# A change to a kernel

A Trainium2 kernel in raw Bass for eight cores. Each change is traced through the code before it is run; then its result is given, and at the end why.

## The inputs

From the reference program:

~~~python
D_MODEL = 1024
BATCH = 2
SEQ = 8192
DEPTH = 1
GRID_W = 64
CTX_LEN = 256
HEAD_DIM = 64
N_Q_HEADS = 8
N_KV_HEADS = 2
GQA_GROUP = N_Q_HEADS // N_KV_HEADS
WINDOW = 128
BLOCK = 128
ROPE_BASE = 10000.0
ROPE_PAIRS = HEAD_DIM // 4
N_GMLP_GROUPS = 8
GMLP_GROUP_DIM = 64
GMLP_WIDTH = N_GMLP_GROUPS * GMLP_GROUP_DIM
CHUNK = 128
FFN_HIDDEN = ((8 * D_MODEL // 3 + 255) // 256) * 256
Q_W = N_Q_HEADS * HEAD_DIM
KV_W = N_KV_HEADS * HEAD_DIM
IN_SPLITS = (Q_W, Q_W + KV_W, Q_W + 2 * KV_W, Q_W + 2 * KV_W + GMLP_WIDTH,
             Q_W + 2 * KV_W + 2 * GMLP_WIDTH, Q_W + 2 * KV_W + 2 * GMLP_WIDTH + D_MODEL)
IN_W = Q_W + 2 * KV_W + 2 * GMLP_WIDTH + 2 * D_MODEL
LN_EPS = 1e-5
NEG_INF = -1e30
DEEPNORM_ALPHA = (2 * DEPTH) ** 0.25
DEEPNORM_BETA = (8 * DEPTH) ** -0.25
kernel_name = 'hybrid_window_gqa_gmlp_dit_block'
def setup_inputs(seed: int = 0) -> dict:
    key = jax.random.key(seed)
    ks = jax.random.split(key, 21)
    f32 = jnp.float32
    def nrm(k, shape, s):
        return jax.random.normal(k, shape, f32) * s
    return {
        'x': nrm(ks[0], (BATCH, SEQ, D_MODEL), 1.0),
        'c': nrm(ks[1], (BATCH, D_MODEL), 1.0),
        'ctx': nrm(ks[2], (BATCH, CTX_LEN, D_MODEL), 1.0),
        'c_ctx': nrm(ks[3], (D_MODEL,), 1.0),
        'w_ada': nrm(ks[4], (DEPTH, D_MODEL, 6 * D_MODEL), 0.5 * D_MODEL ** -0.5),
        'b_ada': nrm(ks[5], (DEPTH, 6 * D_MODEL), 0.02),
        'w_in': nrm(ks[6], (DEPTH, D_MODEL, IN_W), D_MODEL ** -0.5),
        'attn_sink': nrm(ks[7], (DEPTH, N_Q_HEADS), 0.5),
        'gmlp_ln_g': 1.0 + nrm(ks[8], (DEPTH, GMLP_WIDTH), 0.02),
        'gmlp_ln_b': nrm(ks[9], (DEPTH, GMLP_WIDTH), 0.02),
        'w_spatial': nrm(ks[10], (DEPTH, N_GMLP_GROUPS, CHUNK, CHUNK), CHUNK ** -0.5),
        'b_spatial': 1.0 + nrm(ks[11], (DEPTH, N_GMLP_GROUPS, CHUNK), 0.02),
        'w_branch_a': nrm(ks[12], (DEPTH, Q_W, D_MODEL), Q_W ** -0.5),
        'w_branch_b': nrm(ks[13], (DEPTH, GMLP_WIDTH, D_MODEL), GMLP_WIDTH ** -0.5),
        'w_out': nrm(ks[14], (DEPTH, D_MODEL, D_MODEL), DEEPNORM_BETA * D_MODEL ** -0.5),
        'ln1_g': 1.0 + nrm(ks[15], (DEPTH, D_MODEL), 0.02),
        'ln1_b': nrm(ks[16], (DEPTH, D_MODEL), 0.02),
        'w_ffn_in': nrm(ks[17], (DEPTH, D_MODEL, 2 * FFN_HIDDEN), D_MODEL ** -0.5),
        'w_ffn_out': nrm(ks[18], (DEPTH, FFN_HIDDEN, D_MODEL), DEEPNORM_BETA * FFN_HIDDEN ** -0.5),
        'ln2_g': 1.0 + nrm(ks[19], (DEPTH, D_MODEL), 0.02),
        'ln2_b': nrm(ks[20], (DEPTH, D_MODEL), 0.02),
    }
~~~

## The kernel

This version passes the check below. Parts that the changes do not touch are left out, as marked.

~~~python
import numpy as np
from contextlib import ExitStack
import concourse.bass as bass
import concourse.mybir as mybir
from concourse.bass_utils import run_bass_kernel_spmd
F32 = mybir.dt.float32
BF16 = mybir.dt.bfloat16
AF = mybir.ActivationFunctionType
ALU = mybir.AluOpType
NCORES = 8
D = 1024
T = 2048
NT = 16
NTG = 4
TH = 2304
CTX = 256
FFH = 2816
NR = 11
NEARLY = 7
ALPHA = 2.0 ** 0.25
EPS = 1e-5
SEQ = 8192
EXPSET = ('exp',)
GELUSET = ('gelu',)
SILUSET = ('silu',)
TANHSET = ('exp', 'gelu', 'silu')
class Tile:
    def __init__(self, spots):
        self.spots = spots
        self.spot = None
        self.givers = 0
        self.left = 0
        self.gave = []
def flat(ops):
    out = []
    stack = [ops]
    while stack:
        a = stack.pop()
        if a is None:
            continue
        if isinstance(a, Op):
            out.append(a)
        else:
            stack.extend(a)
    return out
class Op:
    def __init__(self, eng, prio, cost, fn, after, behind, takes, gives, tab, key, nbytes):
        self.eng, self.prio, self.cost, self.fn = eng, prio, cost, fn
        self.takes, self.gives, self.tab, self.key, self.nbytes = takes, gives, tab, key, nbytes
        self.after = flat(after)
        self.behind = flat(behind)
        self.next = []
        self.open = 0
        self.done = None
        self.tick = None
        self.num = 0
        self.swap = 4.0
class Plan:
    ENG = ('pe', 'act', 'dve', 'pool', 'sp')
    LAG = {'pe': 0.24, 'act': 0.10, 'dve': 0.10, 'pool': 1.2, 'sp': 0.1}
    SLACK = {'pe': 0.12, 'act': 0.15, 'dve': 0.15, 'pool': 0.2, 'sp': 0.05}
    def __init__(self):
        self.ops = []
        self.q = {e: [] for e in self.ENG}
        self.seq = []
    def op(self, eng, prio, cost, fn, after=(), behind=(), takes=(), gives=(), tab=None):
        o = Op(eng, prio, cost, fn, after, behind, list(takes), list(gives), tab, None, 0)
        for t in o.gives:
            t.givers += 1
        o.num = len(self.ops)
        self.ops.append(o)
        return o
    def dma(self, eng, prio, kb, fn, key, after=(), behind=(), takes=(), gives=()):
        o = Op(eng, prio, 0.06 if eng == 'sp' else 0.9, fn, after, behind, list(takes), list(gives), None, key, kb * 1024)
        for t in o.gives:
            t.givers += 1
        o.num = len(self.ops)
        self.ops.append(o)
        return o
    def arrange(self):
        unit_free = {}
        unit_of = {}
        now = {e: 0.0 for e in self.ENG}
        ready = {e: [] for e in self.ENG}
        table = [None]
        flights = {'pool': [], 'sp': []}
        def share(now_):
            at = {'pool': 0, 'sp': 0}
            rest = {e: flights[e][0][1].nbytes if flights[e] else 0 for e in flights}
            t = 0.0
            while any(at[e] < len(flights[e]) for e in flights):
                live = [e for e in flights if at[e] < len(flights[e]) and flights[e][at[e]][0] <= t]
                coming = [flights[e][at[e]][0] for e in flights if at[e] < len(flights[e]) and flights[e][at[e]][0] > t]
                if not live:
                    t = min(coming)
                    continue
                rate = 320e3 if len(live) == 1 else 150e3
                step = min([rest[e] / rate for e in live] + [c - t for c in coming])
                t += step
                for e in live:
                    rest[e] -= step * rate
                    if rest[e] < 1.0:
                        o = flights[e][at[e]][1]
                        if o.done is None or o.done > now_:
                            o.done = t + 1.2
                        at[e] += 1
                        rest[e] = flights[e][at[e]][1].nbytes if at[e] < len(flights[e]) else 0
        for o in self.ops:
            o.open = len(o.after) + len(o.behind)
            for a in o.after + o.behind:
                a.next.append(o)
            for t in o.takes:
                t.left = t.givers
        for o in self.ops:
            if o.open == 0:
                ready[o.eng].append(o)
        def spot_for(t, busy):
            best = None
            for s in t.spots:
                if any(unit_of.get(u) is not None or u in busy for u in s):
                    continue
                at = max([unit_free.get(u, (0.0, ()))[0] for u in s])
                if best is None or at < best[0]:
                    best = (at, s)
            return best
        def estimate(o):
            at = now[o.eng]
            for a in o.after:
                at = max(at, a.done + (0.02 if a.eng == o.eng and a.key is None and o.eng == 'pe' else self.LAG[a.eng] if a.key is None else 0.1))
            busy = set()
            spots = []
            for t in o.takes:
                b = spot_for(t, busy)
                if b is None:
                    return None
                at = max(at, b[0])
                busy.update(b[1])
                spots.append(b[1])
            return at, spots
        left = len(self.ops)
        while left:
            best = None
            for e in self.ENG:
                cand = []
                for o in ready[e]:
                    r = estimate(o)
                    if r is None:
                        continue
                    at, spots = r
                    if o.tab is not None and table[0] not in o.tab:
                        at += o.swap
                    cand.append((at, o, spots))
                if not cand:
                    continue
                lo = min(c[0] for c in cand) + self.SLACK[e]
                c = min((c for c in cand if c[0] <= lo), key=lambda c: (c[1].prio, c[1].num))
                if best is None or c[0] < best[0]:
                    best = c
            if best is None:
                raise RuntimeError('stuck')
            at, o, spots = best
            e = o.eng
            if o.tab is not None and table[0] not in o.tab:
                at += 1.3 - o.swap
                table[0] = o.tab[0]
            ready[e].remove(o)
            for t, s in zip(o.takes, spots):
                t.spot = s
                for u in s:
                    for g in unit_free.get(u, (0.0, ()))[1]:
                        if g not in o.after:
                            o.after.append(g)
                    unit_of[u] = t
            now[e] = at + o.cost
            if o.key is not None:
                flights[e].append((at + (3.8 if e == 'pool' else 1.8), o))
                share(at)
            else:
                o.done = at + o.cost
            o.start = at
            for t in o.gives:
                t.left -= 1
                t.gave.append(o)
                if t.left == 0:
                    when = max(g.done + (self.LAG[g.eng] if g.key is None else 0.1) for g in t.gave)
                    for u in t.spot:
                        unit_of[u] = None
                        unit_free[u] = (when, tuple(t.gave))
            self.q[e].append(o)
            self.seq.append(o)
            left -= 1
            for n in o.next:
                n.open -= 1
                if n.open == 0:
                    ready[n.eng].append(n)
        self.span = max(o.done for o in self.ops)
    def emit(self, nc, es):
        awaited = set()
        for e in self.ENG:
            for o in self.q[e]:
                for a in o.after:
                    awaited.add(a)
        count = {}
        for e in self.ENG:
            for o in self.q[e]:
                if o.key is not None:
                    k = 'd_' + (o.key if isinstance(o.key, str) else o.key())
                    count[k] = count.get(k, 0) + 16
                    o.tick = (k, count[k])
                elif o in awaited:
                    k = 's_' + e
                    count[k] = count.get(k, 0) + 1
                    o.tick = (k, count[k])
        sems = {k: es.enter_context(nc.semaphore(k)) for k in count}
        known = {e: {} for e in self.ENG}
        waits = {}
        for o in self.seq:
            k = known[o.eng]
            ws = []
            for a in sorted(o.after, key=lambda a: -a.done):
                if a.eng == o.eng == 'pe':
                    continue
# ... lines 223 to 239 left out
        for e in self.ENG:
            def body(engine, e=e):
                for o in self.q[e]:
                    for s, n in waits[o]:
                        engine.wait_ge(sems[s], n)
                    ins = o.fn(engine)
                    if o.tick is not None:
                        ins.then_inc(sems[o.tick[0]], 16 if o.key is not None else 1)
                if e == 'sp':
                    for k, n in sorted(final.items()):
                        engine.wait_ge(sems[k], n)
            reg[e](body)
def layout():
    L = {}
    at = 0
    def put(name, n):
        nonlocal at
        L[name] = at
        at += (n + 31) // 32 * 32
    put('ident', 256); put('identf', 512); put('masks', 1024)
    put('esink', 32); put('esk', 32); put('modc', 384); put('badac', 384); put('sc', 32); put('cvec', 64)
    put('epsv', 32); put('neghalf', 32)
    put('stt', 12 * 64); put('mv', 12 * 32); put('dens', 4 * 64)
    put('bsbc', 2048); put('wst', 2048)
    at = (at + 63) // 64 * 64
    put('h', 32768)
    put('qg', 32768)
    put('vn', 16384)
    put('kT', 4608); put('vaug', 4768); put('kcT', 512); put('vcaug', 544)
    put('pt', 10240); put('sbt', 4096); put('yatm', 2048)
    assert at - L['kT'] >= 16384 + 8192 + 2048
    put('u', 0)
    L['end'] = L['u'] + 92 * 1024
    assert L['end'] <= 207 * 1024, L['end']
    return L
def build_nc():
    nc = bass.Bass("TRN2", target_bir_lowering=False)
    es = ExitStack()
    P = Plan()
    L = layout()
    def din(name, shape):
        return nc.dram_tensor(name, list(shape), F32, kind="ExternalInput").ap()
# ... lines 282 to 303 left out
    out_d = nc.dram_tensor("out", [T, D], F32, kind="ExternalOutput").ap()
    arena = es.enter_context(nc.sbuf_tensor("arena", [128, 207 * 512], BF16))
    psum = es.enter_context(nc.psum_tensor("psum", [128, 4096], F32))
    def V(off, dt, *shape):
        n = int(np.prod(shape))
        a = arena[:, off // 2: off // 2 + n * (2 if dt == F32 else 1)]
        if dt == F32:
            a = a.bitcast(F32)
        if len(shape) == 2:
            a = a.rearrange('p (a b) -> p a b', a=shape[0])
        elif len(shape) == 3:
            a = a.rearrange('p (a b c) -> p a b c', a=shape[0], b=shape[1])
        return a
    def bank(t):
        b = t.spot[0][1]
        return psum[:, b * 512: b * 512 + 512 * len(t.spot)]
    def bankb(t):
        return bank(t).bitcast(BF16)
    def banks(*bs):
        return Tile([(('ps', b),) for b in bs])
    def pairs(*bs):
        return Tile([(('ps', b), ('ps', b + 1)) for b in bs])
    def slot(name, *ids):
        return Tile([((name, i),) for i in ids])
    def sid(t):
        return t.spot[0][1]
    U0 = L['u']
    KB = 1024
# ... lines 332 to 351 left out
    wst = V(L['wst'], BF16, 8, 128)
    hT = V(L['h'], BF16, 8, T)
    qg = [(V(L['qg'] + 8 * KB * g, BF16, 4, 512), V(L['qg'] + 8 * KB * g + 4 * KB, BF16, 4, 512)) for g in range(NTG)]
    vn = V(L['vn'], BF16, NT, 512)
# ... lines 356 to 374 left out
    def act_cost(n, ptrs=0):
        return 0.19 + 0.093 * ptrs + n / 1200.0
    lane = {'pool': [], 'sp': []}
    def queue(eng, prio, kb, fn, key, after=(), takes=(), apart=False):
        o = P.dma(eng, prio, kb, fn, key, after=after, behind=[] if apart else lane[eng][-1:], takes=takes)
        if not apart:
            lane[eng].append(o)
        return o
    def load(eng, prio, kb, dst, src, key, **kw):
        if eng == 'pool':
            return queue('pool', prio, kb, lambda e: e.dma_start(out=dst, in_=src, max_dma_last_dim=4096), key, **kw)
        return queue('sp', prio, kb, lambda e: e.dma_start(out=dst, in_=src), key, **kw)
    ld_cvec = load('sp', 0.0, 8, cvec, cvec_d, 'cvec')
    ld_badac = load('sp', 0.1, 48, badac.rearrange('p a b c -> p (a b c)'), badac_d, 'badac')
# ... lines 389 to 392 left out
    op_sc = P.op('act', 0.0, 0.3, lambda e: e.activation(out=sc, in_=cvec, func=AF.Silu), after=[ld_cvec], tab=SILUSET)
    modc_ready = {}
    ada_last = []
    def ada(n, kinds, prio, spots, after=(), psb=(4, 5), apart=False):
# ... lines 397 to 400 left out
        ps = banks(*psb)
        def mm(e):
            wb = V(o_a4[sid(w)], BF16, 8, 256)
            b = bank(ps)
            for i in range(2):
                for k in range(8):
                    ins = e.matmul(b[:, 2 * i:2 * i + 2], lhsT=wb[:, k, i * 128:(i + 1) * 128], rhs=sc[:, k:16:8],
                                   start=(k == 0), stop=(k == 7))
            return ins
# ... lines 410 to 413 left out
        else:
            pick = lambda v: v[:, ka:ka + 2, ca, :]
        modc_ready[kinds[0]] = modc_ready[kinds[1]] = P.op('dve', prio - 40, 0.2, lambda e: e.tensor_tensor(
            out=pick(modc), in0=bank(ps)[:, 0:4].rearrange('p (a b) -> p a b', a=2), in1=pick(badac), op=ALU.add),
            after=[m, plus_one], gives=[ps])
# ... lines 419 to 421 left out
    def stat(prio, srcs, n, after, eps, halves=False):
        w = len(srcs)
        st = Tile([tuple(('st', i + x) for x in range(w)) for i in range(0, 12, w)])
        m = 6 * n // 512
        b = []
        for i, src in enumerate(srcs):
            def f(e, hs, i=i, src=src):
                for h in hs:
                    ins = e.bn_stats(out=stt[:, sid(st) + i, 6 * h:6 * h + 6], in_=src()[:, 512 * h:512 * h + 512])
                return ins
            if halves:
                a = []
                for h in range(2):
                    a.append(P.op('dve', prio, 0.66, lambda e, f=f, h=h: f(e, [h]), after=[after[i][h]], behind=a,
                                  takes=[st] if h == 0 else []))
            else:
                a = P.op('dve', prio, 0.66 * n / 512, lambda e, f=f: f(e, range(n // 512)), after=after[i], takes=[st] if i == 0 else [])
            b.append(P.op('dve', prio - 40, 0.21, lambda e, i=i: e.bn_aggr(
                out=mv[:, sid(st) + i, 0:2], in_=stt[:, sid(st) + i, 0:m]), after=[a]))
        v = P.op('dve', prio - 40, 0.17, lambda e: e.tensor_scalar(
            out=mv[:, sid(st):sid(st) + w, 4], in0=mv[:, sid(st):sid(st) + w, 1], scalar1=eps, scalar2=None, op0=ALU.add), after=b)
        r = P.op('pool', prio - 40, 0.75, lambda e: e.tensor_tensor(
            out=mv[:, sid(st):sid(st) + w, 2], in0=mv[:, sid(st):sid(st) + w, 4], in1=neghalf[:, 0:w], op=ALU.pow),
            after=[v, ms_nh])
        mean_ready[r] = b
        return r, st
    def mean_of(st, i=0):
        return mv[:, sid(st) + i, 0:1]
    def rstd_of(st, i=0):
        return mv[:, sid(st) + i, 2:3]
    def minus_of(st, i=0):
        return mv[:, sid(st) + i, 3:4]
    def minus(st, prio, r, w=1):
        return P.op('dve', prio, 0.17, lambda e: e.scalar_tensor_tensor(
            out=mv[:, sid(st):sid(st) + w, 3], in0=mv[:, sid(st):sid(st) + w, 0], scalar=-1.0,
            in1=mv[:, sid(st):sid(st) + w, 2], op0=ALU.mult, op1=ALU.mult), after=[r])
    xn_of = {}
    xn_last = [None]
    t_h = {}
    def norm_pair(name, i0, srcs, prio, engs, after=(), room=(0, 1, 2, 3)):
        xs, xvs, lds = [], [], []
        for i in range(2):
            x = slot('xr', *room)
            lds.append(queue('sp', prio, 512, lambda e, x=x, i=i: e.dma_start(out=V(o_xr[sid(x)], F32, 1024), in_=srcs[i]),
                             'x_%s_%d' % (name, i0 + i), after=after, takes=[x]))
            xs.append(x)
            xvs.append(lambda x=x: V(o_xr[sid(x)], F32, 1024))
        r, st = stat(prio, xvs, 1024, [[ld] for ld in lds], EPS)
        m = minus(st, prio, r, 2) if 'act' in engs else None
        for i in range(2):
            xb = slot('xnb', 0, 1, 2, 3)
            xbv = lambda xb=xb: V(o_xnb[sid(xb)], BF16, 1024)
            order = [xn_last[0]]
            if engs[i] != 'act':
                n = P.op(engs[i], prio, 0.83 if engs[i] == 'dve' else 4.0, lambda e, i=i, xbv=xbv: e.tensor_scalar(
                    out=xbv(), in0=xvs[i](), scalar1=mean_of(st, i), scalar2=rstd_of(st, i), op0=ALU.subtract, op1=ALU.mult),
                    after=[r], behind=order, takes=[xb], gives=[xs[i], st])
            else:
                n = P.op('act', prio, 1.24, lambda e, i=i, xbv=xbv: e.activation(
                    out=xbv(), in_=xvs[i](), func=AF.Identity, scale=rstd_of(st, i), bias=minus_of(st, i)),
                    after=[m], behind=order, takes=[xb], gives=[xs[i], st])
            xn_of['%s_%d' % (name, i0 + i)] = (n, xb, [])
            xn_last[0] = n
        return lds
    def turn(names, prio, c2, put, psb=(4, 5)):
        ps = banks(*psb)
        def f(e):
            b = bankb(ps)
            for ci in range(2):
                for i, nm in enumerate(names):
                    xb = V(o_xnb[sid(xn_of[nm][1])], BF16, 1024)
                    c = 2 * c2 + ci
                    ins = e.transpose(b[:, ci * 512 + i * 128: ci * 512 + (i + 1) * 128], xb[:, c * 128:(c + 1) * 128], ident)
            return ins
        tr = P.op('pe', prio, 0.5, f, after=[xn_of[n][0] for n in names] + [ld_ident], takes=[ps],
                  gives=[xn_of[n][1] for n in names])
        for nm in names:
            xn_of[nm][2].append(tr)
        put(ps, tr)
    def modulate_out(e, eng, dst, src, ks, kb, c, which):
        if eng == 'act':
            return e.activation(out=dst, in_=src, func=AF.Identity, scale=modc[:, ks, c, which:which + 1],
                                bias=modc[:, kb, c, which:which + 1])
        return e.tensor_scalar(out=dst, in0=src, scalar1=modc[:, ks, c, which:which + 1],
                               scalar2=modc[:, kb, c, which:which + 1], op0=ALU.mult, op1=ALU.add)
    t_hal, t_hc = {}, {}
    tr_last = []
    alternate = lambda n: ['dve' if (c + 1) * n // 8 > c * n // 8 else 'act' for c in range(8)]
    HALEV = alternate(4)
    HEV = {1: alternate(4), 2: alternate(4), 3: alternate(4)}
    for i in (0, 2):
        norm_pair('0', i, [xh[(i + x + 1) * 128:(i + x + 2) * 128, :] for x in range(2)], 0.2 + i * 0.1, ('dve', 'dve'))
    raw0 = {}
    for c2 in range(4):
        def put0(ps, tr, c2=c2):
            for ci in range(2):
                c = 2 * c2 + ci
                raw0[c] = P.op('act', 1.0 + c * 0.1, 0.55, lambda e, ci=ci, c=c: e.activation(
                    out=hT[:, c, 0:512], in_=bankb(ps)[:, ci * 512:(ci + 1) * 512], func=AF.Copy), after=[tr], gives=[ps])
        turn(['0_%d' % i for i in range(4)], 1.0 + c2 * 0.1, c2, put0, (4, 5, 6, 7))
    ada_ld = []
    for c in range(8):
        ada_ld.append(ada(c, [(0, c), (1, c)], 0.5 + c, range(8), psb=(0, 1, 2, 3)))
        t_h[(0, c)] = P.op('dve', 1.5 + c, 0.41, lambda e, c=c: modulate_out(
            e, 'dve', hT[:, c, 0:512], hT[:, c, 0:512], 1, 0, c, 0), after=[raw0[c], modc_ready[(0, c)], modc_ready[(1, c)]])
    ld_wq = [load('pool', 11 + p, 512, wq[:, 2 * p:2 * p + 2].rearrange('p a b -> p (a b)'), wq_d[p], 'wq%d' % p) for p in range(4)]
    ld_wkv = [load('pool', 16 + 0.1 * p, 512, wkv[:, 4 * p:4 * p + 4].rearrange('p a b -> p (a b)'), wkv_d[p], 'wkv%d' % p) for p in range(2)]
    ld_wu = [load('pool', 18 + m, 512, wu[:, m].rearrange('p a b -> p (a b)'), wu_d[m], 'wu%d' % m) for m in range(4)]
    ms_v = P.op('pool', 5, 0.3, lambda e: e.memset(vaug[:, :, :, 64:66], 1.0))
    ms_vc = P.op('pool', 5, 0.2, lambda e: e.memset(vcaug[:, :, :, 64:66], 1.0))
    def norm_group(name, srcs, prio, after, engs=('act', 'act'), room=(0, 1, 2, 3)):
        lds = []
        for i in (0, 2):
            lds += norm_pair(name, i, srcs[i:i + 2], prio + 0.1 * i, engs, after, room)
        tds = []
        for i in range(4):
            n, xb, turned_by = xn_of['%s_%d' % (name, i)]
            if name != 'hal':
                dst = lambda i=i: hT[:, :, int(name) * 512 + i * 128: int(name) * 512 + (i + 1) * 128]
            else:
                dst = lambda i=i: (hal if i < 2 else hcT)[:, :, i % 2 * 128:(i % 2 + 1) * 128]
            td = P.dma('sp', prio + 0.5, 256, lambda e, xb=xb, dst=dst: e.dma_start_transpose(
                out=dst(), in_=V(o_xnb[sid(xb)], BF16, 1024)), lambda xb=xb: 'xnb%d' % sid(xb), after=[n], gives=[xb])
            tr_last.append(td)
            turned_by.append(td)
            tds.append(td)
        for c in range(8):
            need = [modc_ready[(kd, c)] for kd in (0, 1)]
            if name == 'hal':
                eng = HALEV[c]
                cost = 0.58 if eng == 'act' else 0.3
                t_hal[c] = P.op(eng, prio + 0.6, cost, lambda e, c=c, eng=eng: modulate_out(
                    e, eng, hal[:, c, :], hal[:, c, :], 1, 0, c, 0), after=tds[:2] + need)
                t_hc[c] = P.op(eng, prio + 0.6, cost, lambda e, c=c, eng=eng: modulate_out(
                    e, eng, hcT[:, c, :], hcT[:, c, :], 1, 0, c, 1), after=tds[2:] + need)
            else:
                g = int(name)
                eng = HEV[g][c]
                cost = 0.82 if eng == 'act' else 0.55
                t_h[(g, c)] = P.op(eng, prio + 0.6, cost, lambda e, c=c, eng=eng, g=g: modulate_out(
                    e, eng, hT[:, c, g * 512:(g + 1) * 512], hT[:, c, g * 512:(g + 1) * 512], 1, 0, c, 0),
                    after=tds + need)
        return lds
    norm_group('1', [xh[(5 + i) * 128:(6 + i) * 128, :] for i in range(4)], 20, [], ('dve', 'act'), (4, 5, 6, 0, 1, 2, 3))
    ld_rope = queue('sp', 14, 576, lambda e: e.dma_start(out=rope.rearrange('p a b -> p (a b)'), in_=rope_d), 'rope', after=[ada_ld[5]])
    ld_esink = load('sp', 17, 4, esink, esink_d, 'esink')
    op_esk = P.op('act', 60, 0.2, lambda e: e.activation(out=esk, in_=esink, func=AF.Exp), after=[ld_esink], tab=EXPSET)
    ld_identf = load('sp', 17, 64, identf, ident_d, 'identf')
    ld_gl = load('sp', 16.5, 512, V(U0 + 44 * KB, F32, 1024), gl_d, 'gl', after=[ld_wu[1]])
    norm_group('2', [xh[(9 + i) * 128:(10 + i) * 128, :] for i in range(4)], 29, [ld_wu[3]], ('act', 'act'))
    norm_group('hal', [xh[0:128, :], xh[17 * 128:18 * 128, :], ctxb[0:128, :], ctxb[128:256, :]], 30, [ld_wu[3]], ('act', 'act'))
    ld_bsbc = load('sp', 17, 256, bsbc, bsbc_d, 'bsbc')
    ld_wvb = queue('pool', 16, 2048, lambda e: e.dma_start(
        out=wvb.rearrange('p a b -> p (a b)'), in_=wvb_d, max_dma_last_dim=4096), 'wvb', after=[])
    ld_wst = load('pool', 22.1, 512, wst.rearrange('p a b -> p (a b)'), wst_d, 'wst')
    ld_masks = load('pool', 22, 256, masks.rearrange('p a b -> p (a b)'), masks_d, 'masks')
    ZPOOL = 0
    MASKPE = 0
    PU = (0, 1, 2, 3)
    t_q, t_k, t_gu, t_v, t_vc, t_vn = {}, {}, {}, {}, {}, {}
    wq_done, wkv_done, wu_done, wvb_done, rope_done = [], [], [], [], []
    gelus = {g: [] for g in range(NTG)}
    hal_done, rt_done, raw_done, gv_done = [], [], [], []
    qk_mm = []
    def rotate(prio, after, srcs, nt, heads, t0, step, gives, dst, wait):
        n = nt * heads * 64
        rt = slot('rt', 0, 1)
        def rot(h):
            v = V(o_mg + 4 * KB * sid(rt) + 2 * KB * h, F32, n)
            return v.rearrange('p (t x d) -> p t x d', t=nt, d=32)
        def table(h):
            v = rope[:, t0:t0 + step * (nt - 1) + 1:step, 32 * h:32 * h + 32]
            return v.unsqueeze(2).to_broadcast([128, nt, 2 * heads, 32])
        a = P.op('dve', prio - 40, n / 512.0 * 0.55 + 0.14, lambda e: e.tensor_tensor(
            out=rot(0), in0=srcs(), in1=table(0), op=ALU.mult), after=after + [ld_rope], takes=[rt])
        b = P.op('dve', prio - 40, n / 512.0 * 0.55 + 0.14, lambda e: e.tensor_tensor(
            out=rot(1), in0=srcs(), in1=table(1), op=ALU.mult), after=[a], gives=gives)
        rope_done.append(b)
        qr = slot('qr', 0, 1)
        res = lambda: V(o_sg + 6 * KB + KB * sid(qr), BF16, n).rearrange('p (x h d) -> p x h d', h=2, d=32)
        half = lambda v, h: v.rearrange('p t (x h) d -> p (t x) h d', h=2)[:, :, h]
        sums = []
        for h, op in ((0, ALU.subtract), (1, ALU.add)):
            sums.append(P.op('pool', prio - 40, n / 1024.0 * 1.3 + 0.2, lambda e, h=h, op=op: e.tensor_tensor(
                out=res()[:, :, h], in0=half(rot(0), h), in1=half(rot(1), 1 - h), op=op), after=[a, b], behind=list(sums),
                takes=[qr] if h == 0 else [], gives=[rt]))
        rt_done.extend(sums)
        td = P.dma('sp', prio - 40, n / 4, lambda e: e.dma_start_transpose(out=dst, in_=V(o_sg + 6 * KB + KB * sid(qr), BF16, n)),
                   lambda: 'qr%d' % sid(qr), after=sums + [wait], gives=[qr])
        raw_done.append(td)
        return td
    def hg(g):
        return lambda k: hT[:, k, g * 512:(g + 1) * 512]
    def hneed(g):
        return [t_h[(g, c)] for c in range(8)]
    def kv_out(prio, ps, after, nt, t0, step, dst, ms):
        src = lambda: bank(ps)[:, 0:256 * nt].rearrange('p (t y) -> p t y', t=nt)
        tv = P.op('act', prio - 40, act_cost(128 * nt), lambda e: e.activation(
            out=vaug[:, t0:t0 + step * (nt - 1) + 1:step, :, 0:64],
            in_=src()[:, :, 128:256].rearrange('p t (a b) -> p t a b', a=2), func=AF.Copy), after=after + [ms], gives=[ps])
        tk = rotate(prio, after + [tv], lambda: src()[:, :, 0:128].rearrange('p t (x d) -> p t x d', d=32), nt, 2, t0, step, [ps], dst, None)
        for i in range(nt):
            t_v[t0 + step * i] = tv
        return tk
    def proj_qk(g, prio, busy=()):
        ps = pairs(4, 6) if g == 0 else pairs(0, 2)
        def f(e):
            for i in range(4):
                for k in range(8):
                    ins = e.matmul(bank(ps)[:, i * 256:(i + 1) * 256], lhsT=hT[:, k, (4 * g + i) * 128:(4 * g + i + 1) * 128],
                                   rhs=wkv[:, k], start=(k == 0), stop=(k == 7))
            return ins
        last = [P.op('pe', prio, 3.46, f, after=hneed(g) + ld_wkv, takes=[ps])]
        wkv_done.extend(last)
        qk_mm.append(last[0])
        t_k[g] = kv_out(prio, ps, last, 4, 4 * g + 1, 1, kT[:, 128 + g * 512: 640 + g * 512].rearrange('p (a b) -> p a b', a=4), ms_v)
        qs = [banks(*PU) for i in range(4)]
        mm = {}
        for p in range(4 if g == 0 else 1):
            ks = range(2 * p, 2 * p + 2) if g == 0 else range(8)
            for i in range(4):
                def f(e, i=i, ks=ks):
                    for k in ks:
                        ins = e.matmul(bank(qs[i]), lhsT=hT[:, k, (4 * g + i) * 128:(4 * g + i + 1) * 128],
                                       rhs=wq[:, k], start=(k == 0), stop=(k == 7))
                    return ins
                mm[i] = P.op('pe', prio + 0.5 + 0.5 * i, 0.217 * len(ks), f, after=[t_h[(g, k)] for k in ks] +
                             [ld_wq[k // 2] for k in ks] + [mm.get(i)], takes=[qs[i]] if p == 0 else [])
        for i in range(4):
# ... lines 651 to 654 left out
    def proj_u(g, prio, busy=()):
        for m in range(4):
            pu = banks(*PU)
            def f(e, m=m, pu=pu):
                for k in range(8):
                    ins = e.matmul(bank(pu), lhsT=wu[:, m, k], rhs=hT[:, k, g * 512:(g + 1) * 512], start=(k == 0), stop=(k == 7))
                return ins
            mm = P.op('pe', prio + m, 1.73, f, after=hneed(g) + [ld_wu[m]], takes=[pu])
# ... lines 663 to 667 left out
    def proj_v(g, prio, busy=()):
        for i in range(4):
            j = 4 * g + i
            pb = banks(*PU)
            def f(e, j=j, pb=pb):
                for k in range(8):
                    ins = e.matmul(bank(pb), lhsT=hT[:, k, j * 128:(j + 1) * 128], rhs=wvb[:, k], start=(k == 0), stop=(k == 7))
                return ins
            mm = P.op('pe', prio + i, 1.73, f, after=hneed(g) + [ld_wvb], takes=[pb])
# ... lines 677 to 682 left out
            me = 'dve' if i % 2 == 0 else 'pool'
            if me == 'dve' or not ZPOOL:
                mi = minus(st, prio + i - 20, r)
                z = P.op('act', prio + i - 20, 0.82, lambda e, st=st, gvs=gvs: e.activation(
# ... lines 687 to 700 left out
    def fh(e):
        for i in range(2):
            for k in range(8):
                ins = e.matmul(bank(ph)[:, i * 256:(i + 1) * 256], lhsT=hal[:, k, i * 128:(i + 1) * 128], rhs=wkv[:, k],
                               start=(k == 0), stop=(k == 7))
        return ins
# ... lines 707 to 709 left out
    def fkc(e):
        for k in range(8):
            ins = e.matmul(bank(pc)[:, 0:256], lhsT=wkv[:, k, 0:128], rhs=hcT[:, k, :], start=(k == 0), stop=(k == 7))
        return ins
# ... lines 714 to 716 left out
    def fvc(e):
        for i in range(2):
            for k in range(8):
                ins = e.matmul(bank(pvc)[:, i * 128:(i + 1) * 128], lhsT=hcT[:, k, i * 128:(i + 1) * 128], rhs=wkv[:, k, 128:256],
                               start=(k == 0), stop=(k == 7))
        return ins
# ... lines 723 to 725 left out
        after=[mvc, ms_vc], gives=[pvc])
# ... lines 727 to 730 left out
    c1 = P.op('dve', 58, 0.5, lambda e: e.tensor_copy(out=gl2(0), in_=glb), after=[ld_gl], takes=[gh])
    c2 = P.op('dve', 58, 0.75, lambda e: e.tensor_tensor(out=gl2(1), in0=glb, in1=gl2(0), op=ALU.subtract), after=[c1])
    pg = banks(*PU)
    def fgl(e):
        for c in range(4):
            for gi in range(2):
                for h in range(2):
                    x = (2 * c + gi) * 64
                    ins = e.matmul(bank(pg)[gi * 64:(gi + 1) * 64, c * 128:(c + 1) * 128],
                                   lhsT=gl2(h)[:, x:x + 64], rhs=wst[:, 2 * c + gi, :], start=(h == 0), stop=(h == 1))
        return ins
    m1 = P.op('pe', 58, 0.7, fgl, after=[c1, c2, ld_wst, ld_bsbc], takes=[pg], gives=[gh])
    t_bs = P.op('dve', 58, 0.69, lambda e: e.tensor_tensor(out=bsbc, in0=bank(pg), in1=bsbc, op=ALU.add),
                after=[m1, ld_bsbc], gives=[pg])
    glb_done = [c2]
    shut = V(U0 + 46 * KB, BF16, 4, 128)
    t_shut = P.op('dve', 58.5, 0.4, lambda e: e.tensor_scalar(
        out=shut, in0=masks, scalar1=-1.0, scalar2=1e30, op0=ALU.add, op1=ALU.mult), after=[ld_masks, c2])
    shut_done = []
    proj_qk(1, 62)
    ld_x3 = norm_group('3', [xh[(13 + i) * 128:(14 + i) * 128, :] for i in range(4)], 64, [ld_wu[1]], ('act', 'act'), room=(7, 8, 0, 1, 2, 3))
    turned = [t_h[(g, c)] for g in (2, 3) for c in range(8)]
    for n in range(4):
        ada(8 + n, [(2, 2 * n), (2, 2 * n + 1)], 30 + n, (0, 1), after=[ld_x3[1]])
    def spread(kind, half, prio, psb, dst, after):
        ps = banks(*psb)
        def f(e):
            for i in range(4):
                c = half * 4 + i
                ins = e.matmul(bank(ps)[:, i * 128:(i + 1) * 128],
                               lhsT=modc[:, kind, c, 0:1].to_broadcast([128, 128]), rhs=identf, start=True, stop=True)
            return ins
        m = P.op('pe', prio, 1.0, f, after=[modc_ready[(kind, half * 4 + i)] for i in range(4)] + [ld_identf],
                 behind=after, takes=[ps])
        return P.op('dve', prio, 0.66, lambda e: e.tensor_copy(out=dst[:, half * 512:(half + 1) * 512], in_=bank(ps)),
                    after=[m, after], gives=[ps])
# ... lines 767 to 793 left out
    def attend(j, prio, S, X, pts):
# ... lines 795 to 798 left out
        ready_p, pt_of = {}, {}
        for n, (kd, s) in enumerate(order):
            i = j + s
            if kd == 'w':
                ks = kT[:, i * 128:(i + 1) * 128]
                if i == 0:
# ... lines 805 to 815 left out
            mi = None
            if kd == 'w' and s != 1:
                mi = (0 if j == 0 else 1) if s == 0 else (3 if j == NT - 1 else 2)
            ex = []
            for kv in ((0,), (1,)) if j < 4 else ((0, 1),):
                sp = banks(*S) if j < 4 else pairs(*S)
                def f(e, sp=sp, ks=ks, kv=kv, mi=mi if j < MASKPE else None):
                    b = bank(sp)
                    for i, x in enumerate(kv):
                        ins = e.matmul(b[:, i * 512:(i + 1) * 512], lhsT=ks[x * 64:(x + 1) * 64, :],
                                       rhs=qv[x * 64:(x + 1) * 64, :, jt * 128:(jt + 1) * 128], start=True, stop=mi is None)
                        if mi is not None:
                            ins = e.matmul(b[:, i * 512:(i + 1) * 512], lhsT=ident,
                                           rhs=shut[:, mi:mi + 1, :].to_broadcast([128, 4, 128]), start=False, stop=True)
                    return ins
                mm = P.op('pe', prio + n * 0.1, 0.42 if mi is not None and j < MASKPE else 0.2 * len(kv), f, after=need + tile_q(j) + ([t_shut] if mi is not None and j < MASKPE else []),
                          behind=[s_last, gelus[(1, 2, 3)[min(j // 2, 2)]]], takes=[sp])
                s_last = mm
                x = P.op('act', prio + n * 0.1, 1.03 if len(kv) == 2 else 0.62, lambda e, ptv=ptv, sp=sp, kv=kv: e.activation(
                    out=ptv()[:, 4 * kv[0]:4 * kv[0] + 4 * len(kv)].rearrange('p a b -> p (a b)'), in_=bank(sp), func=AF.Exp, scale=0.125),
                    after=[mm, hal_done if j < 4 else xn_free], behind=list(ex), takes=[pt] if kv[0] == 0 else [], gives=[sp], tab=EXPSET)
                x.swap = 0.0 if j in (0, 2, 4) and n == 0 else 4.0
                ex.append(x)
            exps.append(mm)
            if mi is not None and j < MASKPE:
                shut_done.append(mm)
            elif mi is not None:
                me = 'dve' if s == 2 and j >= 4 else 'pool'
                ex = P.op(me, prio + n * 0.1, 1.1 if me == 'dve' else 2.2, lambda e, ptv=ptv, mi=mi: e.tensor_tensor(
                    out=ptv(), in0=ptv(), in1=masks[:, mi:mi + 1, :].to_broadcast([128, 8, 128]), op=ALU.mult),
# ... lines 846 to 853 left out
        for kv in range(2):
            ob = banks(*X)
            def f(e, kv=kv, ob=ob):
                b = bank(ob).rearrange('p (a b) -> p a b', a=4)
                for h in range(4):
                    for x, n in enumerate(pv_order):
                        kd, s = order[n]
                        pt = pt_of[n]
                        pv = V(o_pt[sid(pt)], BF16, 8, 128)
                        vs = vaug[:, j + s, kv, 0:65] if kd == 'w' else vcaug[:, s, kv, 0:65]
                        ins = e.matmul(b[:, h, 0:65], lhsT=pv[:, kv * 4 + h, :], rhs=vs, start=(x == 0), stop=(x == 4))
                return ins
# ... lines 866 to 882 left out
        def fg(e):
            for c in range(4):
                for gi in range(2):
                    ins = e.matmul(bank(gb)[gi * 64:(gi + 1) * 64, c * 128:(c + 1) * 128],
                                   lhsT=vn[:, j, (2 * c + gi) * 64:(2 * c + gi + 1) * 64], rhs=wst[:, 2 * c + gi, :], start=True, stop=True)
            return ins
# ... lines 889 to 920 left out
    def merge(m, g, prio, psb):
# ... lines 922 to 925 left out
        for n, (kind, base) in enumerate((('a', 8), ('b', 16))):
            ps = banks(*psb)
            def f(e, ps=ps, base=base):
                for k in range(8):
                    ins = e.matmul(bank(ps), lhsT=wc1[m][:, base + k], rhs=hT[:, k, g * 512:(g + 1) * 512],
                                   start=(k == 0), stop=(k == 7))
                return ins
# ... lines 933 to 943 left out
            def f(e, ps=ps, n=n):
                for k in range(4):
                    ins = e.matmul(bank(ps), lhsT=wc1[m][:, 4 * n + k], rhs=qg[g][n][:, k, :], start=(k == 0), stop=(k == 3))
                return ins
# ... lines 948 to 961 left out
    xb_last = []
    def residual(g, base, step, psb, tb, ld_ln):
        tiles = []
        for i in range(4):
            t = 4 * g + i
            prio = base + step * i - i
            xs = xm[g][:, i, :]
            ld = P.dma('sp', prio + i, 512, lambda e, xs=xs, t=t: e.dma_start(out=xs, in_=xh[(t + 1) * 128:(t + 2) * 128, :]),
# ... lines 970 to 973 left out
                def f(e, ps=ps, h=h, i=i):
                    for k in range(8):
                        ins = e.matmul(bank(ps), lhsT=mg[g][:, k, i * 128:(i + 1) * 128], rhs=woutb[:, k, h * 512:(h + 1) * 512],
                                       start=(k == 0), stop=(k == 7))
                    return ins
# ... lines 979 to 997 left out
            td = P.dma('sp', prio + i, 256, lambda e, xbv=xbv, t=t: e.dma_start_transpose(
                out=hT[:, :, t * 128:(t + 1) * 128], in_=xbv()), lambda xb=xb: 'xb%d' % sid(xb),
                after=[n] + [h_done[(m_, g)] for m_ in range(8)], gives=[xb])
            tr_last.append(td)
# ... lines 1002 to 1005 left out
            for c in range(8):
                t_h2[(g, i // 2, c)] = P.op('act', prio + i, 0.57 if 'act' == 'act' else 0.41, lambda e, c=c, cut=cut: modulate_out(
                    e, 'act', hT[:, c, cut], hT[:, c, cut], 4, 3, c, 0),
                    after=tiles[-2:] + [modc_ready[(3, c)], modc_ready[(4, c)]])
    for m in range(8):
        merge(m, 0, 140.0 + 3 * m, (0, 1))
    ada_all = list(ada_last)
    ld_ln1 = load('sp', 200, 1024, V(o_m, F32, 2048), ln1_d, 'ln1', after=ada_all + t_wo)
    MU, DU = (0, 1, 2, 3), (4, 5, 6, 7)
# ... lines 1015 to 1037 left out
    g2bc = V(L['bsbc'], F32, 1024)
    gmlp_done = list(t_yb.values()) if isinstance(t_yb, dict) else list(t_yb)
    t_g2 = [spread(5, h, 480, DU, g2bc, gmlp_done) for h in range(2)]
    ld_ln2 = load('sp', 640, 1024, V(o_m, F32, 2048), ln2_d, 'ln2', after=[t_xm[t] for t in range(NT)] + tr_last, apart=True)
# ... lines 1042 to 1045 left out
    def weights(r, prio):
        s = r % 4
        w1v[r] = V(o_w1[s], BF16, 8, 512)
        w2v[r] = V(o_w2[s], BF16, 2, 1024)
        ld_w1[r] = load('pool', prio, 2048, w1v[r].rearrange('p a b -> p (a b)'), wff1_d[r], 'w1_%d' % r, after=w1_free[s])
        st = V(o_wo + 8 * KB * (r % 2), F32, 2, 1024)
        ld = load('sp', prio, 1024, st.rearrange('p a b -> p (a b)'), wff2_d[r], 'w2_%d' % r,
                  after=[stage_busy[r % 2] or wo_all])
        t_w2[r] = P.op('pool', prio + 1, 4.6, lambda e: e.tensor_tensor(
            out=w2v[r], in0=st, in1=g2bc.unsqueeze(1).to_broadcast([128, 2, 1024]), op=ALU.mult),
            after=[ld, t_g2, w2_free[s]])
        stage_busy[r % 2] = t_w2[r]
# ... lines 1058 to 1061 left out
    def gu(r, fi, t0, nt, prio, dst, after):
        pg, pu = banks(*MU), banks(*MU)
        n = 128 * nt
        h2 = lambda k: hT[:, k, t0 * 128:t0 * 128 + n]
        need = [t_h2[(t // 4, t % 4 // 2, c)] for t in range(t0, t0 + nt, 2) for c in range(8)]
        def f(e, ps=None, lo=0):
            for k in range(8):
                ins = e.matmul(bank(ps)[:, 0:n], lhsT=w1v[r][:, k, lo:lo + 128], rhs=h2(k), start=(k == 0), stop=(k == 7))
            return ins
# ... lines 1071 to 1083 left out
    def dn(rounds, t, prio, last=False):
        xs = xm[t // 4][:, t % 4, :]
        i = t % 4
        for h in range(2):
            ps = banks(*DU)
            def f(e, ps=ps, h=h):
                n = 0
                for r in rounds:
                    for fi in range(2):
                        ins = e.matmul(bank(ps), lhsT=actv[(r, fi, t)],
                                       rhs=w2v[r][:, fi, h * 512:(h + 1) * 512], start=(n == 0), stop=(n == 2 * len(rounds) - 1))
                        n += 1
                return ins
            mm = P.op('pe', prio, 0.433 * len(rounds), f, after=[t_act[(r, fi, t)] for r in rounds for fi in range(2)] +
                      [t_w2[r] for r in rounds], takes=[ps])
            for r in rounds:
# ... lines 1100 to 1153 left out
    base = 600.0 + 50 * NEARLY
    def late_gu(t0, nt, prio, step):
        for n, r in enumerate(late):
            for fi in range(2):
                lo = t0 % 4 * 128
                gu(r, fi, t0, nt, prio + step * (2 * n + fi), buf[t0 // 4 % 2][:, n, fi, lo:lo + 128 * nt], bfree[t0 // 4 % 2])
    def late_dn(t0, nt, prio, step):
        done = []
        for t in range(t0, t0 + nt):
            dn(late, t, prio + step * (t - t0))
            final(t, prio + step * (t - t0))
            done += dn_mm[(late[0], t)]
        bfree[t0 // 4 % 2] = done
# ... lines 1167 to 1180 left out
def _rope_table(start):
    pos = np.arange(start - 128, start - 128 + TH)
    inv = 10000.0 ** (-np.arange(16, dtype=np.float64) / 16)
    ang = np.concatenate([(pos // 64)[:, None] * inv, (pos % 64)[:, None] * inv], 1)
    both = np.concatenate([np.cos(ang), np.sin(ang)], 1).astype(np.float32)
    return np.ascontiguousarray(both.reshape(18, 128, 64).transpose(1, 0, 2)).reshape(128, 18 * 64)
HEAD_ORDER = list(range(0, 16)) + list(range(32, 48)) + list(range(16, 32)) + list(range(48, 64))
def prep_inputs(inp):
# ... lines 1189 to 1197 left out
    def ktile(w):
        n = w.shape[1]
        return np.ascontiguousarray(w.reshape(8, 128, n).transpose(1, 0, 2)).reshape(128, 8 * n)
    def part(kind, cc):
        return w_ada[:, kind * 1024 + cc * 128: kind * 1024 + (cc + 1) * 128]
# ... lines 1203 to 1255 left out
    for core in range(NCORES):
# ... lines 1257 to 1260 left out
        lo = max(start - 128, 0)
        hi = min(start + T + 128, SEQ)
        xhalo[lo - (start - 128): hi - (start - 128)] = x[b, lo:hi]
        cv = np.zeros((128, 16), np.float32)
# ... lines 1265 to 1268 left out
        m.update(xh=xhalo, ctxb=np.ascontiguousarray(ctx[b]), cvec=cv, rope=_rope_table(start),
                 masks=np.ascontiguousarray(mk))
        in_maps.append(m)
    return in_maps
_NC_CACHE = {}
def kernel(**inputs):
    in_maps = prep_inputs(inputs)
    if 'nc' not in _NC_CACHE:
        _NC_CACHE['nc'] = build_nc()
    nc = _NC_CACHE['nc']
    res = run_bass_kernel_spmd(nc, in_maps, core_ids=list(range(NCORES)))
    out = np.zeros((2, SEQ, D), np.float32)
    for core in range(NCORES):
        b = core // 4
        seg = core % 4
        out[b, seg * T:(seg + 1) * T] = res.results[core]["out"]
    return out
~~~

## The check

Each version is built for the chip and then run in the instruction-level simulator with its race detector on. The run must end, and the outputs must be finite and agree with the reference within bounds. A version can fail by a data race, a semaphore race, a deadlock, NaN or inf, wrong values, a read of memory that it has not written, or a refusal by the build. The simulator fills memory that was never written with NaN and refuses most reads of bytes that still belong to an earlier tile. The race detector takes semaphore waits and drains, with what follows from them, as order. Queue order serves between TensorE's matmuls and transposes, except in the row-tile case below; on another engine it does not order a compute instruction's write after an earlier compute instruction's read, whatever the distance. It also counts as data races, when nothing orders them, two engines on one PSUM bank and 32-partition quadrant, reads included; two matmuls from different row tiles of one tiling mode into one bank and quadrant; and two Pool instructions in which different Q7 cores both read or both write the same 16 partitions, the cores being counted from each operand's start partition. A wait on an engine's compute instruction covers its earlier compute instructions. Most reads of SBUF or PSUM bytes last written under another tensor's name are refused, padding included.

## Change 1, to the kernel above

~~~diff
--- before.py
+++ after.py
@@ -94,11 +94,13 @@
                 if not live:
                     t = min(coming)
                     continue
-                rate = 320e3 if len(live) == 1 else 150e3
-                step = min([rest[e] / rate for e in live] + [c - t for c in coming])
+                rate = {e: 320e3 if len(live) == 1 else 150e3 for e in live}
+                if len(live) == 2 and not isinstance(flights['sp'][at['sp']][1].key, str):
+                    rate = {'sp': 21e3, 'pool': 300e3}
+                step = min([rest[e] / rate[e] for e in live] + [c - t for c in coming])
                 t += step
                 for e in live:
-                    rest[e] -= step * rate
+                    rest[e] -= step * rate[e]
                     if rest[e] < 1.0:
                         o = flights[e][at[e]][1]
                         if o.done is None or o.done > now_:
@@ -533,6 +535,17 @@
         lds = []
         for i in (0, 2):
             lds += norm_pair(name, i, srcs[i:i + 2], prio + 0.1 * i, engs, after, room)
+        if name == '1':
+            for c2 in range(4):
+                def put(ps, tr, c2=c2):
+                    for ci in range(2):
+                        c = 2 * c2 + ci
+                        eng = HEV[1][2 * c2]
+                        t_h[(1, c)] = P.op(eng, prio + 0.6, 0.78 if eng == 'act' else 0.61, lambda e, ci=ci, c=c, eng=eng: modulate_out(
+                            e, eng, hT[:, c, 512:1024], bankb(ps)[:, ci * 512:(ci + 1) * 512], 1, 0, c, 0),
+                            after=[tr] + [modc_ready[(kd, c)] for kd in (0, 1)], gives=[ps])
+                turn(['1_%d' % i for i in range(4)], prio + 0.5, c2, put)
+            return lds
         tds = []
         for i in range(4):
             n, xb, turned_by = xn_of['%s_%d' % (name, i)]
~~~

### Trace

1. The diff, hunk by hunk.
- Hunk 1, `share` in `arrange`: `rate` becomes a dict per queue. When both queues are live and the head `sp` flight has a callable key (the transposing DMAs, among them keys `xnb%d`, `qr%d`, `xb%d`), the rates are 21e3 and 300e3. It touches `o.done` only.
- Hunk 2, `norm_group` for `name == '1'`: the four `dma_start_transpose` into `hT[:, :, 512:1024]` and the eight in-place modulations go. Four `turn` calls come in (TensorE transposes into one PSUM bank of `psb=(4, 5)`), each followed by two `modulate_out` from `bankb(ps)` into `hT[:, c, 512:1024]`. It touches the `xnb` slots, banks 4 and 5, `modc`, `t_h[(1, c)]` and `tr_last`.

2. Hunk 1. Can the loop in `share` stall or index out of range? `live` holds only queues with `at[e] < len(flights[e])`, and `len(live) == 2` means `sp` is among them, so `flights['sp'][at['sp']]` exists. `step` is the smallest positive time, so each trip either finishes a flight or reaches the next arrival. `o.done` feeds `estimate` and the sort of waits, so the order in `self.q` and the chosen spots change. The waits still come from `o.after`, including the givers that `arrange` appends when a spot is reused: `o.after.append(g)`. The new order is only as safe as those edges; step 8 returns to this.

3. `turn` for group 1, by hand. `bankb(ps)` is 512 fp32 words seen as 1024 bf16 columns. With c2 = 0: ci = 0, i = 0 writes columns 0:128 from `xb[:, 0:128]` of tile `1_0`; ci = 1, i = 3 writes 896:1024 from `xb[:, 128:256]` of `1_3`. With c2 = 3: c = 6, 7, and the last source is `xb[:, 896:1024]`, inside the 1024 columns. Each output is 128 bf16 at unit step from a 4-byte boundary, which the Trainium skill (PSUM — Partial Sum Buffer) gives as the form in which a 2-byte transpose puts each element at its own address; such a transpose overwrites and never accumulates. All 1024 columns are written before `tr` increments, and the readers carry `after=[tr]`.

4. Values. Tile `1_i` holds `xh[(5 + i) * 128 ...]`, core tokens 512 + 128i onward. Column `ci*512 + i*128 + p` of the bank holds token p of tile i, partition holds feature `128c + partition`. `hT[:, c, 512:1024]` receives columns `ci*512:(ci+1)*512`, so token 512 + 128i + p lands at its own column. The arguments `1, 0, c, 0` equal those of the removed modulation. `c`, `ci`, `eng` are bound as defaults and `ps` belongs to each call of `put`, so no closure slips. `modc_ready[(kd, c)]` exists for c = 0..7, since the `ada` loop precedes this call.

5. Do two engines read one bank at once? `alternate(4)` gives, for c = 0: `4 // 8 > 0` false, act; c = 1: `8 // 8 > 4 // 8` true, dve; c = 2: `12 // 8 > 8 // 8` false, act. Even c is act, odd c is dve. The new line is `eng = HEV[1][2 * c2]`, index 0, 2, 4, 6, so both readers of every bank are on ScalarE. They read disjoint halves of the bank and write different rows c of `hT`. No ScalarE/VectorE pair meets on the bank. The operands are legal: a bf16 PSUM read, fp32 pointer scale and bias from `modc` in SBUF, a bf16 SBUF output.

6. Bank hand-over. `ps` has two givers, the two activations; `t.left = t.givers` is set in `arrange` after all ops exist, so the count is 2. The bank is free only after both, and the next taker gets both in `after`. Trip c2 = 0 takes bank 4 or 5, c2 = 1 the other or the same one once freed, c2 = 2 and 3 wait on earlier readers. The other printed users of 4 and 5 go through the same units `('ps', 4)`, `('ps', 5)`: group 0's `turn`, `pairs(4, 6)` in `proj_qk(0)`, the default `psb` of `ada`. Can `arrange` raise 'stuck'? A turn that holds a bank needs only `modc_ready` of kinds 0 and 1, made in banks `(0, 1, 2, 3)`. Those banks are also `PU`, but the printed group-0 q matmuls start after `t_h[(0, k)]` and `ld_wq`, and `ld_wq` sits behind earlier pool-lane loads; the load inside `ada` is left out. The kv pair can use bank 6 and 7 or take 4 and 5 once freed. No printed cycle forms.

7. The `xnb` slots. Before, each `xb` had one giver, its DMA. Now each has four, one per `turn` (`gives=[xn_of[n][1] for n in names]`), and every turn needs all four tiles live, which is all of slots 0..3. Could group 2 take a slot in between and starve the turns? `order = [xn_last[0]]` chains the normalising ops, so `1_0..1_3` take slots before `2_0`. Group 0's slots come free after its four turns, which do not depend on group 1. `2_0` then waits on all four `tr` of group 1 through `unit_free`, which orders its write after TensorE's reads. The `xr` slots are given by `n` unchanged.

8. Waits that leave with the removed block. The four DMAs no longer enter `tr_last`; `ld_ln2` waits on `tr_last`, and its `after` also holds every `t_xm[t]`, late in the chain that descends from `t_h[(1, c)]`, hence from each `tr`. The key `xnb%d` loses four increments; `emit` counts them afresh, and two DMAs on one key are still separated by slot reuse, since the next writer of the slot waits for the earlier DMA. Readers of `hT` columns 512:1024 wait on `hneed(1)` or `t_h[(1, k)]`, which now name the new writers. `xn_of[nm][2]` receives `tr` in place of `td`; its reader, and `xn_free`, are in lines left out. The wait reduction in `emit` and most of the region-reuse edges in `proj_qk`, `proj_u`, `proj_v`, `attend`, `merge`, `residual` are left out as well. Transposing DMAs remain on `sp` alone, one stream. SBUF use does not grow.

9. Weighing. No printed line gives a fault that is certain. The riskiest new access is the pair of PSUM reads from one bank; `eng = HEV[1][2 * c2]` closes it by putting both on ScalarE, and `gives=[ps]` orders the next TensorE write. The remaining risk is a data race from an ordering that the old schedule gave by accident and the new rates or the lost DMA waits remove, and below that a 'stuck' in `arrange`. Neither shows in the printed lines. The version is expected to pass.

Verdict before the run: it passes the check (chance of passing: 80 in 100).

### Result

The version passed the check.

## Why change 1 passed

A near version failed with a data race:

~~~text
PsumBankConflict: PSUM bank conflict (core 0): DVE READ(psum) and the earlier Activation READ(psum) both use PSUM bank 4, partitions 0-31, and nothing orders them: the earlier instruction is Activation instruction #12 and engine DVE is only synchronized with Activation instructions through #11.
Prior Instruction I-6000 : ACT Activation out=[dt.bfloat16@arena_set+4672:[[105984, 128], [1, 512]]] in=[dt.bfloat16@psum_set+4096:[[8192, 128], [1, 512]], dt.float32@arena_set+464:[[52992, 128], [1, 1]], dt.float32@arena_set+480:[[52992, 128], [1, 1]], 0] func=ActivationFunctionType.Identity  update:S[s_act]++1
[cut]
~~~

From that version to this one:

~~~diff
--- before.py
+++ after.py
@@ -541,5 +541,5 @@
                     for ci in range(2):
                         c = 2 * c2 + ci
-                        eng = HEV[1][c]
+                        eng = HEV[1][2 * c2]
                         t_h[(1, c)] = P.op(eng, prio + 0.6, 0.78 if eng == 'act' else 0.61, lambda e, ci=ci, c=c, eng=eng: modulate_out(
                             e, eng, hT[:, c, 512:1024], bankb(ps)[:, ci * 512:(ci + 1) * 512], 1, 0, c, 0),
~~~

The most exposed place is the pair of `modulate_out` reads that each new `turn` feeds. Both halves, `bankb(ps)[:, ci * 512:(ci + 1) * 512]`, lie in one PSUM bank on the same partitions. Both ops wait only on `tr` and `modc_ready`; neither waits on the other.

The rule comes from the Trainium skill (PSUM — Partial Sum Buffer) and the check counts the same: two engines on one bank and 32-partition quadrant collide, reads against reads and disjoint columns included.

`eng = HEV[1][2 * c2]` keeps it right. `alternate(4)` gives act for even c and dve for odd c, so indices 0, 2, 4, 6 put all eight reads on ScalarE. `gives=[ps]` makes the next taker of the bank wait for both readers.

The near version had `eng = HEV[1][c]`: ci = 0 on ScalarE, ci = 1 on VectorE. Its message names an Activation Identity read of bank 4, I-6000, and an unordered DVE read. I-6000 writes at `arena_set+4672`. `L['h']` is byte 8320, or element 4160, and 4160 + 512 = 4672, so this is `hT[:, 0, 512:1024]`. The DVE read is likely c = 1.

The passing kernel already mixed engines through `HEV[g][c]`, but there both worked in place on disjoint SBUF rows of `hT`, not on PSUM. The chip was not run.

The trace in hindsight. Step 5 decided it: it evaluated `alternate(4)` and found indices 0, 2, 4, 6 all on ScalarE, which rules out the collision that the near version hit. Step 6's list of the printed users of banks 4 and 5 omits `dn` and the `spread` calls on `DU`, which take them through the same units. Steps 6 and 8 rested on left-out lines: the load inside `ada`, `xn_free`, the wait reduction in `emit`, and most of the edges in `proj_qk`, `proj_u`, `proj_v`, `attend`, `merge` and `residual`. Step 8's chain from `t_xm[t]` back to `tr` also runs through unprinted lines. The pass settles, for this schedule in the simulator, that `arrange` does not get stuck and that the new rates and the lost DMA waits expose no race.

To carry over. When a change moves an evacuation from SBUF to a PSUM bank that several ops read, evaluate the engine list index by index. Confirm that all readers of one bank and quadrant share an engine or are ordered by a wait.
